# Start-up of the block: on-chip identity, first input block loaded in halves, first RMS norm with its mean factor folded into the gain broadcast

A Trainium2 kernel in Tile, reviewed for correctness before it was run.

## The reference

~~~python
import math
import jax, jax.numpy as jnp
from jax import lax
import numpy as np
D_MODEL = 1024
BATCH = 1
SEQ = 512
DEPTH = 1
GMLP_WIDTH = 512
GMLP_GROUPS = 4
GMLP_GROUP_DIM = GMLP_WIDTH // GMLP_GROUPS
CHUNK = 128
ATTN_PATTERNS = ((128, 1), (512, 4), (2048, 16))
N_ATTN_GROUPS = len(ATTN_PATTERNS)
HEADS_PER_GROUP = 4
HEAD_DIM = 128
ATTN_GROUP_WIDTH = HEADS_PER_GROUP * HEAD_DIM
ATTN_WIDTH = N_ATTN_GROUPS * ATTN_GROUP_WIDTH
ROPE_DIM = HEAD_DIM // 4
ROPE_THETA = 500000.0
N_BRANCHES = 2
D_FF = 4 * D_MODEL
D_IN = 2 * GMLP_WIDTH + 3 * ATTN_WIDTH + N_BRANCHES * D_MODEL
NORM_EPS = 1e-6
MASK_VALUE = -1e30
kernel_name = "hybrid_gmlp_dilated_attn_encoder_block"
def rms_norm(x, gain):
    xf = x.astype(jnp.float32)
    y = xf * lax.rsqrt(jnp.mean(xf * xf, axis=-1, keepdims=True) + NORM_EPS)
    return (y * gain.astype(jnp.float32)).astype(x.dtype)
def layer_norm(x, gain, bias):
    xf = x.astype(jnp.float32)
    mu = jnp.mean(xf, axis=-1, keepdims=True)
    var = jnp.mean(jnp.square(xf - mu), axis=-1, keepdims=True)
    y = (xf - mu) * lax.rsqrt(var + NORM_EPS)
    return (y * gain.astype(jnp.float32) + bias.astype(jnp.float32)).astype(x.dtype)
def partial_rope(t):
    S = t.shape[1]
    half = ROPE_DIM // 2
    inv_freq = ROPE_THETA ** (-jnp.arange(0, ROPE_DIM, 2, dtype=jnp.float32) / ROPE_DIM)
    ang = jnp.arange(S, dtype=jnp.float32)[:, None] * inv_freq[None, :]
    cos = jnp.cos(ang)[None, :, None, :]
    sin = jnp.sin(ang)[None, :, None, :]
    tf = t.astype(jnp.float32)
    x1, x2, rest = tf[..., :half], tf[..., half:ROPE_DIM], tf[..., ROPE_DIM:]
    out = jnp.concatenate([x1 * cos - x2 * sin, x2 * cos + x1 * sin, rest], axis=-1)
    return out.astype(t.dtype)
def dilated_window_attention(q, k, v, dilation, radius):
    B, S, H, Dh = q.shape
    L = S // dilation
    nb = -(-L // radius)
    Lp = nb * radius
    def strided(t):
        return t.astype(jnp.float32).reshape(B, L, dilation, H, Dh).transpose(0, 2, 1, 3, 4)
    qs, ks, vs = strided(q), strided(k), strided(v)
    qb = jnp.pad(qs, ((0, 0), (0, 0), (0, Lp - L), (0, 0), (0, 0))).reshape(B, dilation, nb, radius, H, Dh)
    def windows(t):
        tb = jnp.pad(t, ((0, 0), (0, 0), (radius, Lp - L + radius), (0, 0), (0, 0)))
        tb = tb.reshape(B, dilation, nb + 2, radius, H, Dh)
        return jnp.concatenate([tb[:, :, :-2], tb[:, :, 1:-1], tb[:, :, 2:]], axis=3)
    kw, vw = windows(ks), windows(vs)
    blk = jnp.arange(nb)[:, None, None]
    qpos = blk * radius + jnp.arange(radius)[None, :, None]
    kpos = blk * radius - radius + jnp.arange(3 * radius)[None, None, :]
    valid = (jnp.abs(qpos - kpos) <= radius) & (kpos >= 0) & (kpos < L)
    scale = 1.0 / math.sqrt(Dh)
    s = jnp.einsum('bdnqhe,bdnkhe->bdnhqk', qb, kw) * scale
    s = jnp.where(valid[None, None, :, None], s, MASK_VALUE)
    m = jnp.max(s, axis=-1, keepdims=True)
    p = jnp.exp(s - m)
    denom = jnp.sum(p, axis=-1, keepdims=True)
    o = jnp.einsum('bdnhqk,bdnkhe->bdnhqe', p, vw) / denom
    lse = (m + jnp.log(denom))[..., 0]
    o = o.transpose(0, 1, 2, 4, 3, 5).reshape(B, dilation, Lp, H, Dh)[:, :, :L]
    o = o.transpose(0, 2, 1, 3, 4).reshape(B, S, H, Dh)
    lse = lse.transpose(0, 1, 2, 4, 3).reshape(B, dilation, Lp, H)[:, :, :L]
    lse = lse.transpose(0, 2, 1, 3).reshape(B, S, H)
    return o, lse
def gmlp_spatial_gating(z, ln_gain, ln_bias, w_spatial, b_spatial):
    B, S, _ = z.shape
    u, v = z[..., :GMLP_WIDTH], z[..., GMLP_WIDTH:]
    v = layer_norm(v, ln_gain, ln_bias)
    v = v.reshape(B, S // CHUNK, CHUNK, GMLP_GROUPS, GMLP_GROUP_DIM)
    sv = jnp.einsum('bcsge,gts->bctge', v, w_spatial) + b_spatial.T[None, None, :, :, None]
    return u * sv.reshape(B, S, GMLP_WIDTH)
def setup_inputs(seed: int = 0) -> dict:
    key = jax.random.key(seed)
    ks = jax.random.split(key, 17)
    f32 = jnp.float32
    def nrm(k, shape, scale):
        return jax.random.normal(k, shape, f32) * scale
    def gain(k, shape):
        return 1.0 + 0.05 * jax.random.normal(k, shape, f32)
    return {
        "x": jax.random.normal(ks[0], (BATCH, SEQ, D_MODEL), f32),
        "norm_mix_pre": gain(ks[1], (DEPTH, D_MODEL)),
        "w_in": nrm(ks[2], (DEPTH, D_MODEL, D_IN), D_MODEL ** -0.5),
        "b_gate": nrm(ks[3], (DEPTH, N_BRANCHES * D_MODEL), 0.02),
        "ln_v_gain": gain(ks[4], (DEPTH, GMLP_WIDTH)),
        "ln_v_bias": nrm(ks[5], (DEPTH, GMLP_WIDTH), 0.02),
        "w_spatial": nrm(ks[6], (DEPTH, GMLP_GROUPS, CHUNK, CHUNK), CHUNK ** -0.5),
        "b_spatial": gain(ks[7], (DEPTH, GMLP_GROUPS, CHUNK)),
        "w_branch_a": nrm(ks[8], (DEPTH, GMLP_WIDTH, D_MODEL), GMLP_WIDTH ** -0.5),
        "w_branch_b": nrm(ks[9], (DEPTH, ATTN_GROUP_WIDTH, D_MODEL), ATTN_GROUP_WIDTH ** -0.5),
        "w_out": nrm(ks[10], (DEPTH, D_MODEL, D_MODEL), D_MODEL ** -0.5),
        "norm_mix_post": gain(ks[11], (DEPTH, D_MODEL)),
        "norm_mlp_pre": gain(ks[12], (DEPTH, D_MODEL)),
        "w_up": nrm(ks[13], (DEPTH, D_MODEL, D_FF), D_MODEL ** -0.5),
        "w_down": nrm(ks[14], (DEPTH, D_FF, D_MODEL), D_FF ** -0.5),
        "norm_mlp_post": gain(ks[15], (DEPTH, D_MODEL)),
    }
def reference(x, norm_mix_pre, w_in, b_gate, ln_v_gain, ln_v_bias, w_spatial, b_spatial,
              w_branch_a, w_branch_b, w_out, norm_mix_post, norm_mlp_pre, w_up, w_down,
              norm_mlp_post):
    B, S, D = x.shape
    split_points = list(np.cumsum([GMLP_WIDTH * 2, ATTN_WIDTH, ATTN_WIDTH, ATTN_WIDTH]))
    h = x
    for l in range(DEPTH):
        n = rms_norm(h, norm_mix_pre[l])
        proj = jnp.einsum('bsd,de->bse', n, w_in[l])
        z_gmlp, q, k, v, gates = jnp.split(proj, split_points, axis=-1)
        y_a = gmlp_spatial_gating(jax.nn.gelu(z_gmlp), ln_v_gain[l], ln_v_bias[l],
                                  w_spatial[l], b_spatial[l])
        n_heads = N_ATTN_GROUPS * HEADS_PER_GROUP
        q = partial_rope(q.reshape(B, S, n_heads, HEAD_DIM))
        k = partial_rope(k.reshape(B, S, n_heads, HEAD_DIM))
        v = v.reshape(B, S, n_heads, HEAD_DIM)
        outs, lses = [], []
        for g, (window, dilation) in enumerate(ATTN_PATTERNS):
            sl = slice(g * HEADS_PER_GROUP, (g + 1) * HEADS_PER_GROUP)
            o_g, lse_g = dilated_window_attention(q[:, :, sl], k[:, :, sl], v[:, :, sl],
                                                  dilation, window // (2 * dilation))
            outs.append(o_g)
            lses.append(lse_g)
        o_all = jnp.stack(outs, axis=0)
        w_mix = jax.nn.softmax(jnp.stack(lses, axis=0), axis=0)
        y_b = jnp.sum(w_mix[..., None] * o_all, axis=0).reshape(B, S, ATTN_GROUP_WIDTH).astype(h.dtype)
        g_all = jax.nn.sigmoid((gates + b_gate[l]).astype(jnp.float32)).astype(h.dtype)
        g_a, g_b = g_all[..., :D_MODEL], g_all[..., D_MODEL:]
        merged = (g_a * jnp.einsum('bse,ed->bsd', y_a, w_branch_a[l])
                  + g_b * jnp.einsum('bse,ed->bsd', y_b, w_branch_b[l]))
        mix_out = jnp.einsum('bsd,de->bse', merged, w_out[l])
        h = h + rms_norm(mix_out, norm_mix_post[l])
        n2 = rms_norm(h, norm_mlp_pre[l])
        hid = jnp.square(jax.nn.relu(jnp.einsum('bsd,df->bsf', n2, w_up[l])))
        mlp_out = jnp.einsum('bsf,fd->bsd', hid, w_down[l])
        h = h + rms_norm(mlp_out, norm_mlp_post[l])
    return h
_drawn_inputs = setup_inputs
def setup_inputs(seed=0):
    import zlib
    import numpy as np
    out = dict(_drawn_inputs(seed))
    spreads = {}
    factors = {'b_gate': 8.0, 'ln_v_bias': 5.045}
    for name, (base, spread) in spreads.items():
        noise = np.random.default_rng([zlib.crc32(name.encode()), seed]).standard_normal(out[name].shape)
        drawn = base * np.exp(spread * noise) if base else spread * noise
        out[name] = __import__('jax').numpy.asarray(drawn.astype(out[name].dtype))
    for name, factor in factors.items():
        out[name] = (out[name] * factor).astype(out[name].dtype)
    return out
~~~

## The kernel before

This version passed the check below.

Parts that the change does not touch are left out, as marked.

~~~python
import math
from contextlib import ExitStack, nullcontext
import numpy as np
import concourse.bass as bass
import concourse.tile as tile
from concourse import mybir
from concourse._compat import with_exitstack
F32 = mybir.dt.float32
F32R = mybir.dt.float32r
AF = mybir.ActivationFunctionType
ALU = mybir.AluOpType
PSUM = bass.MemoryType.PSUM
P = 128
S = 512
D = 1024
KD = D // P
FF = 4096
KF = FF // P
EPS = 1e-6
HD = 128
NH = 4
SCALE = 1.0 / math.sqrt(HD)
NEG = -1e30
GW = 512
COL_U, COL_V = 0, GW
COL_Q, COL_K, COL_VV, COL_G = 1024, 2560, 4096, 5632
ROT = 64
GELU_C = math.sqrt(2.0 / math.pi)
GELU_A = 0.044715
@with_exitstack
def block_kernel(ctx: ExitStack, tc: tile.TileContext, x, norm_mix_pre, w_in, b_gate, ln_v_gain, ln_v_bias,
                 w_spatial, b_spatial, w_branch_a, w_branch_b, w_out, norm_mix_post, norm_mlp_pre, w_up,
                 w_down, norm_mlp_post, ident_c, rope_c, mask_c, perm_c, out):
    nc = tc.nc
    x, out, w_in, w_up, w_down, w_out = x[0], out[0], w_in[0], w_up[0], w_down[0], w_out[0]
    w_branch_a, w_branch_b, w_spatial = w_branch_a[0], w_branch_b[0], w_spatial[0]
    def pool(stack, name, bufs=1, space=None, side=None):
        kw = {"side": side} if side else {}
        if space is not None:
            kw["space"] = space
        return stack.enter_context(tc.tile_pool(name=name, bufs=bufs, reuse_waits="tile", **kw))
    consts = pool(ctx, "consts")
    small = pool(ctx, "small", bufs=4)
    wstack = ExitStack()
    wpool = pool(wstack, "wpool", bufs=3)
    ident = consts.tile([P, P], F32, name="ident")
    cols = consts.tile([P, 32], F32, name="cols")
    neghalf = consts.tile([P, 2], F32, name="neghalf")
    onesq = consts.tile([P, P], F32, name="onesq")
    nc.gpsimd.memset(onesq, 1.0)
    nc.gpsimd.memset(neghalf, -0.5)
    warm = consts.tile([P, 2], F32, name="warm")
    def wload(shape, srcs, name):
        raw = wpool.tile([P] + shape, F32, name=name, tag="raw")
        for dst, src in srcs(raw):
            nc.sync.dma_start(dst, src)
        return raw
    def wsplit(raw, pl=None, bufs=None, tag="w", sub=None):
        pl = pl or wpool
        shape = list(raw.shape)
        hi = pl.tile(shape, F32R, name="hi", tag=tag + "hi", bufs=bufs)
        lo = pl.tile(shape, F32R, name="lo", tag=tag + "lo", bufs=bufs)
# ... lines 63 to 68 left out
    def mm3(ps, a, b, start, stop):
        (ah, al), (bh, bl) = a, b
        nc.tensor.matmul(ps, ah, bh, start=start, stop=False)
        nc.tensor.matmul(ps, ah, bl, start=False, stop=False)
        return nc.tensor.matmul(ps, al, bh, start=False, stop=stop)
    def rstd_of(ss, mult, eps=EPS):
        t = small.tile([P, 1], F32, name="rs_in")
        nc.vector.tensor_scalar(t, ss[:, 0:1], mult, eps, op0=ALU.mult, op1=ALU.add)
        for k in range(1, ss.shape[1]):
            t2 = small.tile([P, 1], F32, name="rs_in2")
            nc.vector.scalar_tensor_tensor(t2, ss[:, k:k + 1], mult, t, op0=ALU.mult, op1=ALU.add)
            t = t2
        r = small.tile([P, 1], F32, name="rs_out")
        nc.gpsimd.tensor_tensor(r, t, neghalf[:, :1], op=ALU.pow)
        return r
    def spacer(stack, nbytes, name, side="right"):
        t = pool(stack, name, side=side).tile([P, nbytes // 4], F32, name=name)
        nc.gpsimd.memset(t, 0.0)
    spacer(ctx, 32, "edge")
    right = ExitStack()
    npool = pool(right, "npool", side="right")
    nh = npool.tile([P, KD, S + ROT], F32R, name="nh")
    nl = npool.tile([P, KD, S + ROT], F32R, name="nl")
    spacer(right, 224, "sedge")
    spool = pool(right, "spool", bufs=4, side="right")
    nmov = {n: spool.tile([P, 2, KD // 2, 256], F32R, name="nt") for n in (6, 5, 7, 4)}
    spacer(right, 32, "redge")
    front = ExitStack()
    psA = pool(front, "psA", space=PSUM)
    nat = slice(ROT, ROT + S)
    attn = ExitStack()
    vst = ExitStack()
# ... lines 101 to 104 left out
    start = ExitStack()
    xpool = pool(start, "xpool", bufs=2)
    w0pool = pool(start, "w0pool", bufs=KD)
    blocks = [1, 2, 3, 0]
    w0 = []
    def load_w0(i):
        raw = xpool.tile([P, 2, GW], F32, name="w0raw", bufs=4)
        nc.sync.dma_start(raw, w_in[i * 256:(i + 1) * 256, COL_VV:COL_VV + GW].rearrange("(k p) c -> p k c", p=P))
        return raw
    def load_x(b):
        xt = xpool.tile([P, D], F32, name="xt", bufs=4)
        if b:
            nc.sync.dma_start(xt, x[b * P - ROT:(b + 1) * P - ROT])
        else:
            nc.sync.dma_start(xt[:ROT], x[S - ROT:])
            nc.sync.dma_start(xt[ROT:], x[:ROT])
        return xt
    grow = xpool.tile([P, D], F32, name="grow", bufs=1)
    nc.vector.memset(grow[:96], 0.0)
    nc.scalar.dma_start(grow[96:97], norm_mix_pre)
    xts = [load_x(blocks[0])]
    nc.gpsimd.dma_start(ident, ident_c)
    w0raw = [load_w0(0), load_w0(1)]
    xts.append(load_x(blocks[1]))
    w0raw += [load_w0(2), load_w0(3)]
    xts.append(load_x(blocks[2]))
    xts.append(load_x(blocks[3]))
    nc.scalar.activation(warm, neghalf, AF.Square)
    for _ in range(3):
        idle = psA.tile([P, P], F32, name="idle", tag="acc", bufs=4)
        spun = nc.tensor.matmul(idle, onesq, onesq, start=True, stop=True)
    pgain = []
    for hf in range(2):
        pgn = psA.tile([P, 512], F32, name="pgn", tag=("y", "T")[hf])
        with tc.issue_after(spun.ins):
            spun = nc.tensor.matmul(pgn, onesq[:97], grow[:97, hf * 512:(hf + 1) * 512], start=True, stop=True)
        pgain.append(pgn)
    idle = psA.tile([P, P], F32, name="idle", tag="acc", bufs=4)
    with tc.issue_after(spun.ins):
        spun = nc.tensor.matmul(idle, onesq, onesq, start=True, stop=True)
    def square_x(b, xt):
        junk = xpool.tile([P, D], F32, name="junk", bufs=1)
        ss = small.tile([P, 2], F32, name="ss")
        for hf in range(2):
            hs = slice(hf * 512, (hf + 1) * 512)
            if hf and b == blocks[0]:
                nc.vector.tensor_tensor_reduce(junk[:, hs], xt[:, hs], xt[:, hs], 1.0, 0.0, ALU.mult, ALU.add, ss[:, 1:2])
            else:
                sq = nc.scalar.activation(junk[:, hs], xt[:, hs], AF.Square, accum_out=ss[:, hf:hf + 1])
        return rstd_of(ss, 1.0 / D), sq
    first_low = []
    def norm_x(b, xt, r):
        xn = xpool.tile([P, D], F32, name="xn")
        for q in range(2):
            hs = slice(q * 512, (q + 1) * 512)
            scaled = nc.vector.scalar_tensor_tensor(xn[:, hs], xt[:, hs], r, pgain[q], op0=ALU.mult, op1=ALU.mult)
            pt = psA.tile([P, 4, P], F32, name="pt", tag="S", bufs=2)
            with tc.issue_after(spun.ins):
                for j in range(4):
                    turned = nc.tensor.transpose(pt[:, j], xn[:, (4 * q + j) * P:(4 * q + j + 1) * P], ident)
            ks, sl = slice(4 * q, 4 * q + 4), slice(b * P, (b + 1) * P)
            hi = nc.scalar.activation(nh[:, ks, sl], pt, AF.Copy)
            lo = nc.vector.tensor_tensor(nl[:, ks, sl], pt, nh[:, ks, sl].bitcast(F32), op=ALU.subtract)
            first_low.append(lo)
        if b == 0:
            nc.scalar.activation(nh[:, :, S:], nh[:, :, :ROT].bitcast(F32), AF.Copy)
            nc.vector.tensor_copy(nl[:, :, S:], nl[:, :, :ROT].bitcast(F32))
        return scaled, hi, lo, turned
    def split_w0(k):
        raw = w0raw[k // 2][:, k % 2]
        hi = w0pool.tile([P, GW], F32R, name="w0hi")
        lo = w0pool.tile([P, GW], F32R, name="w0lo")
        ins = nc.scalar.activation(hi, raw, AF.Copy)
        (nc.gpsimd if k in (5, 6) else nc.vector).tensor_tensor(lo, raw, hi.bitcast(F32), op=ALU.subtract)
        w0.append((hi, lo))
        return ins
    rs = {0: square_x(blocks[0], xts[0])[0]}
    scaled, hi, lo, _ = norm_x(blocks[0], xts[0], rs[0])
    with tc.issue_after(scaled.ins):
        split_w0(0)
        with tc.issue_after(first_low[0].ins):
            split_w0(1)
    with tc.issue_after(hi.ins):
        for k in range(2, 4):
            ins = split_w0(k)
        with tc.issue_after(ins.ins):
            rs[1], sq = square_x(blocks[1], xts[1])
        with tc.issue_after(sq.ins):
            for k in range(4, KD):
                ins = split_w0(k)
    for i in range(4):
        if i + 1 < 4:
            _, hi, lo, turned = norm_x(blocks[i + 1], xts[i + 1], rs[i + 1])
        if i == 0:
            with tc.issue_after(hi.ins):
                for j in (2, 3):
                    rs[j], _ = square_x(blocks[j], xts[j])
        b = blocks[i]
        pv = psA.tile([P, GW], F32, name="pv", tag="acc", bufs=4)
        for k in range(KD):
            sl = slice(b * P, (b + 1) * P)
            with tc.issue_after(turned.ins) if i == 1 and k >= 6 else nullcontext():
                mm3(pv, (nh[:, k, sl], nl[:, k, sl]), w0[k], k == 0, k == KD - 1)
        t = vtmp.tile([P, 2, GW], F32R, name="v0", bufs=2)
        split_into(t[:, 0], t[:, 1], pv)
        nc.gpsimd.dma_start(v0d[:, :, b], t)
    start.close()
    def slabs(wap, c0, nk, ncol, kper):
        for k0 in range(0, nk, kper):
            yield k0, wload([kper, ncol], lambda r: [(r, wap[k0 * P:(k0 + kper) * P, c0:c0 + ncol].rearrange("(k p) c -> p k c", p=P))], "slab")
    def token_major(c0, stationary, evac, half_way=None):
        accs = [psA.tile([P, 512], F32, name="pv", tag="acc", bufs=4) for _ in range(4)]
        for k0, raw in slabs(w_in, c0, KD, 512, 4):
            if k0 and half_way:
                half_way()
            for j in range(0, 4, 2):
# ... lines 221 to 227 left out
    KH = KD // 2
    A, B = slice(0, 256), slice(256, 512)
    nhn, nln = nh[:, :, nat], nl[:, :, nat]
    def four_sums():
        with ExitStack() as st:
            f = pool(st, "fpool").tile([P, KD, S], F32, name="nf")
# ... lines 234 to 246 left out
    for g in range(2):
        def ev(r, ps, g=g):
            t = vtmp.tile([P, GW], F32, name="v12", bufs=4)
            if r % 2:
                nc.vector.tensor_copy(t, ps)
            else:
                nc.scalar.activation(t, ps, AF.Copy)
            nc.gpsimd.dma_start(v12d[g, r * P:(r + 1) * P], t)
        with tc.issue_after(hi.ins), tc.issue_after(lo.ins):
            token_major(COL_VV + (g + 1) * GW, lambda n, k, r: n[:, k, ROT + r * P:ROT + (r + 1) * P], ev)
        if g == 0:
            four_sums()
    vst.close()
    def feature_tile(wh, wl, nk, mh, ml, tag="acc"):
        ps = psA.tile([P, S], F32, name="pf", tag=tag, bufs={"acc": 4, "S": 2, "T": 1, "y": 1}[tag])
        for k in range(nk):
            mm3(ps, (wh[:, k], wl[:, k]), (mh[:, k], ml[:, k]), k == 0, k == nk - 1)
        return ps
    def fcols(wap, c0, nk, n, raw=None):
        return wap[:, c0:c0 + n].rearrange("(k p) c -> p k c", p=P)
    vpool = pool(attn, "vpool")
# ... lines 268 to 270 left out
    def load_v(h):
        hs = slice(h * HD, (h + 1) * HD)
        v0, v12 = vpool.tile([P, 2, 4, HD], F32R, name="v0s"), vpool.tile([P, 2, 4, HD], F32, name="v12s")
        nc.gpsimd.dma_start(v0.rearrange("p a b c -> p (a b) c"), v0d[:, :, :, hs].rearrange("p a b c -> p (a b) c"))
        for g in range(2):
            nc.gpsimd.dma_start(v12[:, g], v12d[g, :, hs].rearrange("(l r) c -> l r c", r=4))
        heads[h] = v0, v12
    gmlp = pool(attn, "gmlp")
    rows = gmlp.tile([32, P], F32, name="rows")
    wsp = gmlp.tile([P, 4, P], F32, name="wsp")
    proj = ExitStack()
    apool = pool(proj, "apool")
    rope = apool.tile([P, 2, S], F32, name="rope")
    masks = apool.tile([P, 6, P], F32, name="masks")
    nc.gpsimd.dma_start(rope, rope_c.rearrange("a p s -> p a s"))
    nc.gpsimd.dma_start(masks, mask_c.rearrange("m p c -> p m c"))
    perm = apool.tile([P, 2 * P + 8], F32, name="perm")
    nc.gpsimd.dma_start(perm, perm_c)
    for i, (vec, n) in enumerate(((b_gate, 16), (ln_v_gain, 4), (ln_v_bias, 4), (norm_mlp_pre, 8))):
        o = (0, 16, 20, 24)[i]
        nc.gpsimd.dma_start(rows[o:o + n], vec[0].rearrange("(a p) -> a p", p=P))
    nc.gpsimd.dma_start(wsp, w_spatial.rearrange("g t s -> t g s"))
    by_r = perm[:, 2 * P:2 * P + 4].unsqueeze(1).unsqueeze(1)
    by_c = perm[:, 2 * P + 4:2 * P + 8].unsqueeze(1).unsqueeze(3)
    def seven(raw, sums, split2, split1):
        raw = raw.rearrange("p (j h) (r c) -> p j (h r) c", h=2, r=2)
# ... lines 297 to 306 left out
    def product(n, ps, w, moving, first):
        (wh, wl), (bh, bl) = w[n], moving[n]
        for j in range(KH):
            for i, (a, b) in enumerate(((wh, bh), (wh, bl), (wl, bh))):
                nc.tensor.matmul(ps, a[:, j], b[:, j], start=first and not (j or i), stop=(j == KH - 1 and i == 2), skip_group_check=True)
    def seven_pairs(n, weights, moving, banks, snap, two, rows, evac, after):
        tail = None
        for i in range(n):
            c2, c1 = rows(i)
            w = weights(i)
            Y, Z, X = banks()
# ... lines 318 to 339 left out
    def split1(src, tag, pl=qkpool):
        hl = pl.tile([P, 2, KH, P], F32R, name=tag)
        split_into(hl[:, 0], hl[:, 1], src)
        return hl[:, 0], hl[:, 1]
    def wsum():
        return wpool.tile([P, KH, 4, P], F32, name="s", tag="raw")
    def seven_qk(raw, g, c2, c1):
        w = seven(raw.rearrange("p k r c -> p k (r c)"), wsum, wsplit, split1)
        Y, Z, X = [psA.tile([P, 512], F32, name="pg", tag="acc", bufs=4)[:, A] for _ in range(3)]
        if g:
            view = lambda ps: ps.rearrange("p (l r) -> p r l", r=4)
            half = lambda d, i: d.rearrange("p (r h l) -> p h r l", r=4, h=2)[:, i]
            snap = lambda nm: qkpool.tile([P, 4, 64], F32, name=nm)
        else:
            view = lambda ps: ps
            half = lambda d, i: d[:, (A, B)[i]]
            snap = lambda nm: qkpool.tile([P, 4, 64], F32, name=nm).rearrange("p r l -> p (r l)")
# ... lines 357 to 360 left out
        while behind and not g:
            tc.add_manual_dep(behind.pop().ins, taken.ins.name, mybir.DependencyInfo(mybir.DependencyClass.NoSync, mybir.DependencyReason.DATA), reason="issue_after")
# ... lines 363 to 377 left out
    def rotate(st, tiles, r0):
        rows = slice(r0, r0 + 32 * len(tiles))
        sw = apool.tile([P, S], F32, name="sw")
        nc.vector.stream_shuffle(sw[rows], st[rows], [(i + 16) % 32 for i in range(32)])
        nc.vector.tensor_tensor(st[rows], st[rows], rope[rows, 0], op=ALU.mult)
        nc.vector.tensor_tensor(sw[rows], sw[rows], rope[rows, 1], op=ALU.mult)
        nc.vector.tensor_tensor(st[rows], st[rows], sw[rows], op=ALU.add)
        return [nc.scalar.activation(d[0:32], st[r0 + 32 * i:r0 + 32 * i + 32], AF.Copy) for i, d in enumerate(tiles)]
    def project_qk(h):
        got, tiles, r0 = {}, [], 0
        load_v(h) if not h else None
        st = apool.tile([P, S], F32, name="st", bufs=2)
        for g in range(3):
            if g == 2:
                st, tiles, r0 = apool.tile([P, S], F32, name="st", bufs=2), [], 64
# ... lines 393 to 397 left out
            pair = [apool.tile([P, S], F32, name=f"{nm}{g}") for nm in "qk"]
            by_seven = g < 2 or h == NH - 1
            if by_seven:
                seven_qk(raw, g, *pair)
            for j, d in enumerate(pair):
                i = r0 + 32 * len(tiles)
                if by_seven:
# ... lines 405 to 412 left out
            if g:
                back = rotate(st, tiles, r0)
                if g == 1 and h == NH - 2:
                    behind.extend(back[2:])
            if g == 1:
                scores_a(h, split_qk(tiles[:2]))
        scores_b(h, got)
    def split_qk(tiles):
        got = {}
        for nm, t in zip("qk", tiles):
            w = S if nm == "q" else S + P
            o = 0 if nm == "q" else ROT
            hi = apool.tile([P, w], F32R, name=f"{nm}0h")
            lo = apool.tile([P, w], F32R, name=f"{nm}0l")
            split_into(hi[:, o:o + S], lo[:, o:o + S], t)
            if nm == "k":
                for z, y in ((hi, nc.scalar), (lo, nc.vector)):
                    zf = z.bitcast(F32)
                    for dst, src in ((z[:, 0:ROT], zf[:, S:S + ROT]), (z[:, S + ROT:], zf[:, ROT:2 * ROT])):
                        if y is nc.scalar:
                            y.activation(dst, src, AF.Copy)
# ... lines 434 to 441 left out
    def softmax_tile(h, ab, i, ps, mask):
        mx = stat[h, "m", ab]
        p = ppool.tile([P, 2, P], F32, name="p")
        nc.vector.tensor_tensor_reduce(p, ps, mask, 1.0, -3.0e38, ALU.add, ALU.max, mx[:, i:i + 1])
        nm = small.tile([P, 1], F32, name="nm", bufs=8)
        nc.vector.tensor_scalar(nm, mx[:, i:i + 1], -SCALE, None, op0=ALU.mult)
        nc.scalar.activation(p, p, AF.Exp, bias=nm, scale=SCALE, accum_out=stat[h, "d", ab][:, i:i + 1])
        probs[h, ab, i] = p
    def scores_b(h, got):
        md = small.tile([P, 2, 4], F32, name="mdb", bufs=2)
        stat[h, "md", "b"], stat[h, "m", "b"], stat[h, "d", "b"] = md, md[:, 0], md[:, 1]
        for r2 in range(2):
            ps = psA.tile([P, 2, 2, P], F32, name="psb", tag="S", bufs=2)
            for rr in range(2):
                r = 2 * r2 + rr
                for g in (1, 2):
                    nc.tensor.matmul(ps[:, rr, g - 1], got["q", g][:, r], got["k", g][:, r], start=True, stop=True)
            for rr in range(2):
                softmax_tile(h, "b", 2 * r2 + rr, ps[:, rr], masks[:, 4:6])
    def scores_a(h, got):
        md = small.tile([P, 2, 4], F32, name="mda", bufs=2)
        stat[h, "md", "a"], stat[h, "m", "a"], stat[h, "d", "a"] = md, md[:, 0], md[:, 1]
        (qh, ql), (kh, kl) = got["q", 0], got["k", 0]
        for c2 in range(2):
            ps = psA.tile([P, 2, 2, P], F32, name="psa", tag="S", bufs=2)
            for cc in range(2):
                c = 2 * c2 + cc
                qs, ks = slice(c * P, (c + 1) * P), slice(c * P, c * P + 2 * P)
                mm3(ps[:, cc], (qh[:, qs], ql[:, qs]), (kh[:, ks], kl[:, ks]), True, True)
            for cc in range(2):
                c = 2 * c2 + cc
                m = (masks[:, 0:3:2], masks[:, 1:3], masks[:, 1:3], masks[:, 1:4:2])[c]
                softmax_tile(h, "a", c, ps[:, cc], m)
    def mix(h):
        mda, mdb = stat[h, "md", "a"], stat[h, "md", "b"]
        shape = [P, 2, 4, 4]
        xa = small.tile(shape, F32, name="xa", bufs=2)
        nc.vector.tensor_tensor(xa, mda.unsqueeze(3).to_broadcast(shape), by_r.to_broadcast(shape), op=ALU.mult)
        bank = {"tag": "S", "bufs": 2} if h == NH - 1 else {"tag": "T"}
        pp = psA.tile(shape, F32, name="pp", **bank)
        nc.tensor.matmul(pp, perm[:, 0:P], xa, start=True, stop=True)
        xb = small.tile(shape, F32, name="xb", bufs=2)
        nc.vector.tensor_tensor(xb, pp, by_c.to_broadcast(shape), op=ALU.mult)
        mab = small.tile([P, 2, 4], F32, name="mab", bufs=2)
        nc.vector.tensor_reduce(mab, xb.rearrange("p m c r -> p m r c"), axis=mybir.AxisListType.X, op=ALU.add)
        big = small.tile([P, 4], F32, name="big", bufs=2)
        nc.vector.tensor_tensor(big, mab[:, 0], mdb[:, 0], op=ALU.max)
        e = small.tile([P, 2, 4], F32, name="e", bufs=2)
# ... lines 490 to 492 left out
        z = small.tile([P, 2, 4], F32, name="z", bufs=2)
# ... lines 494 to 497 left out
        cf = small.tile([P, 2, 4], F32, name="cf", bufs=2)
# ... lines 499 to 501 left out
        xc = small.tile(sq, F32, name="xc", bufs=2)
        nc.vector.tensor_tensor(xc, cf[:, 0:1].unsqueeze(2).to_broadcast(sq), by_c.to_broadcast(sq), op=ALU.mult)
        pc = psA.tile(sq, F32, name="pc", **bank)
        nc.tensor.matmul(pc, perm[:, P:2 * P], xc, start=True, stop=True)
        xd = small.tile(sq, F32, name="xd", bufs=2)
        nc.vector.tensor_tensor(xd, pc, by_r.to_broadcast(sq), op=ALU.mult)
        ca = small.tile([P, 4], F32, name="ca", bufs=2)
# ... lines 509 to 521 left out
    def attend_steps(h, tag="T", nb=1):
        v0, v12 = heads[h]
        py = psA.tile([P, S], F32, name="py", tag="y")
        pta_h, pta_l = [], []
        for k2 in range(2):
            pt = psA.tile([P, 2, 2, P], F32, name="pt", tag=tag, bufs=nb)
# ... lines 528 to 535 left out
            hi = ppool.tile([P, 2, 2, P], F32R, name="ptah", bufs=2)
            lo = ppool.tile([P, 2, 2, P], F32R, name="ptal", bufs=2)
# ... lines 538 to 542 left out
        def turn_b(r2):
            pt = psA.tile([P, 2, 2, P], F32, name="pt", tag=tag, bufs=nb)
# ... lines 545 to 547 left out
            t = ppool.tile([P, 2, 2, P], F32, name="ptb", bufs=2)
# ... lines 549 to 573 left out
        else:
            t = ypool.tile([P, 2, S], F32R, name="yb")
# ... lines 576 to 582 left out
    ybh = cpool.tile([P, NH, S], F32R, name="ybh")
    ybl = cpool.tile([P, NH, S], F32R, name="ybl")
# ... lines 585 to 588 left out
    yah = yapool.tile([P, 4, S], F32R, name="yah")
    yal = yapool.tile([P, 4, S], F32R, name="yal")
    gst = ExitStack()
    gpool = pool(gst, "gpool", side="right")
    sbias = gpool.tile([P, 4, P], F32, name="sbias")
    nc.gpsimd.dma_start(sbias.rearrange("p g t -> p (g t)"), b_spatial.rearrange("o g t -> o (g t)").to_broadcast([P, 4 * P]))
    def gelu2(ps, dst):
        t = gpool.tile([P, S], F32, name="gt", bufs=2)
# ... lines 597 to 600 left out
    wst = gpool.tile([P, 4, P], F32, name="wst")
    def spatial_weights():
        pt = psA.tile([P, 32], F32, name="ptr", tag="acc", bufs=4)
        nc.tensor.transpose(pt, rows, ident[:32, :32])
        nc.vector.tensor_copy(cols, pt)
        pt = psA.tile([P, 4, P], F32, name="pt", tag="acc", bufs=4)
# ... lines 607 to 609 left out
        pt = psA.tile([P, 4, P], F32, name="prs", tag="acc", bufs=4)
# ... lines 611 to 613 left out
    vln = gpool.tile([P, 4, GW], F32, name="vln")
    normed = []
    def evac_v(c, ps):
        v = vln[:, c]
        gelu2(ps, v)
        st6 = small.tile([P, 6], F32, name="st6")
        nc.vector.bn_stats(st6, v)
        mv = small.tile([P, 2], F32, name="mv")
# ... lines 622 to 627 left out
    for g2 in range(2):
        raw = wload([KD, 2 * P], lambda r: [(r, fcols(w_in, COL_U + g2 * 2 * P, KD, 2 * P))], "uw")
        for j in range(2):
            g = 2 * g2 + j
            wh, wl = wsplit(raw[:, :, j * P:(j + 1) * P], sub=nc.gpsimd)
            ps = psA.tile([P, S], F32, name="pf", tag="acc" if g else "T", bufs=4 if g else 1)
# ... lines 634 to 639 left out
            u = gpool.tile([P, S], F32, name="u", bufs=2)
# ... lines 641 to 644 left out
            pg = psA.tile([P, 4, P], F32, name="pg", tag="acc", bufs=4)
            for c in range(4):
                nc.tensor.matmul(pg[:, c], vln[:, c, g * P:(g + 1) * P], wst[:, g], start=True, stop=True)
            t = gpool.tile([P, 4, P], F32, name="sv")
# ... lines 649 to 655 left out
    mh = mpool.tile([P, KD, S], F32R, name="mh")
    ml = mpool.tile([P, KD, S], F32R, name="ml")
# ... lines 658 to 661 left out
    GSTD = 1
# ... lines 663 to 673 left out
    def gate_rows(i):
        d = i + GSTD
        gs[d] = gapool.tile([P, 2, S], F32, name="gs")
        return gs[d][:, 0], gs[d][:, 1]
    def gate_raw(d):
        raw = wload([KD, 2, P], lambda r: [(r[:, :, 1 - br], fcols(w_in, COL_G + br * D + d * P, KD, P)) for br in range(2)], "gw")
        rawb[d] = gapool.tile([P, 2, 4, P], F32, name="bw")
# ... lines 681 to 687 left out
    def gate_banks():
        return [psA.tile([P, 512], F32, name="pg" + tag, tag=tag, bufs=nb)[:, A] for tag, nb in (("acc", 4), ("acc", 4), ("S", 2))]
# ... lines 690 to 697 left out
    def branches(d):
        g = gs.pop(d)
        for br in (1, 0):
            bhl = gapool.tile([P, 2, 4, P], F32R, name=f"b{br}")
# ... lines 702 to 714 left out
    seven_pairs(KD - GSTD, gate_weights, nmov, gate_banks, lambda nm, nb: gapool.tile([P, 256], F32, name=nm, bufs=nb), 1,
# ... lines 716 to 729 left out
    gain = hpool.tile([P, D], F32, name="gain", bufs=1)
# ... lines 731 to 733 left out
    KH = KD // 2
    def n2_tile():
        return n2pool.tile([P, KH, 256], F32R, name="n2", tag="n2")
# ... lines 737 to 739 left out
    n2f = fpool.tile([P, KD, S], F32, name="n2f")
    def all_banks():
        return [[psB.tile([P, 512], F32, name="pd", tag=tg, bufs=4) for _ in range(2)] for tg in ("tp", "tp", "acc", "acc")]
    def post_norm(pss, gain, ys, dst, res, junk):
        ss = small.tile([P, 2], F32, name="ss2")
# ... lines 745 to 753 left out
    accs = [[psB.tile([P, 512], F32, name="pd", tag=tg, bufs=4) for _ in range(2)] for tg in ("acc",) * 4]
# ... lines 755 to 760 left out
    for j in range(2):
        hl = prepool.tile([P, 2, KD, P], F32R, name="pre", tag="pre")
# ... lines 763 to 767 left out
    def turn(t):
        ts_ = slice(t * P, (t + 1) * P)
        xn = xns.pop(t)
        for q in range(2):
            pt = psB.tile([P, 4, P], F32, name="pt2", tag="tp", bufs=4)
# ... lines 773 to 785 left out
    for t in range(4):
        ts_ = slice(t * P, (t + 1) * P)
        h2 = hpool.tile([P, D], F32, name="h2")
# ... lines 789 to 797 left out
        xn = ypool.tile([P, D], F32, name="xn2")
# ... lines 799 to 801 left out
        ss = small.tile([P, 2], F32, name="ss")
# ... lines 803 to 808 left out
    for w in early:
        stds.append((psB.tile([P, S], F32, name="pu", tag="acc", bufs=4), *w))
# ... lines 811 to 820 left out
    def split_back(src, shape):
        hl = wback.tile([P, 2] + shape, F32R, name="hl", tag="hl")
# ... lines 823 to 833 left out
    hid.append(hida.tile([P, 8, S], F32, name="hid"))
    def raw_up(i):
        raw = (third if i > 1 and i % 3 == 1 else wback).tile([P, KD, 2 * P], F32, name="upw", tag="raw", bufs=1 if i > 1 and i % 3 == 1 else 2)
        nc.sync.dma_start(raw, fcols(w_up, i * 2 * P, KD, 2 * P))
        return raw
    NSTD = 2
    for i in range(1, NSTD):
        raw = raw_up(i)
        for j in range(2):
            wh, wl = split_back(raw[:, :, j * P:(j + 1) * P], [KD, P])
            stds.append((psB.tile([P, S], F32, name="pu", tag="acc", bufs=4), wh, wl))
            up_half(*stds[-1], 0)
    for f, (ps, wh, wl) in enumerate(stds):
        up_half(ps, wh, wl, 1)
        nc.scalar.activation(hid_of(f), ps, AF.Relu)
        if f % 2:
            nc.scalar.activation(hid[0][:, f - 1:f + 1], hid[0][:, f - 1:f + 1], AF.Square)
    pst.close()
    spacer(up, 32, "tedge", "left")
# ... lines 853 to 855 left out
    A, B = slice(0, 256), slice(256, 512)
    with tc.issue_after(turned.ins):
# ... lines 858 to 862 left out
        for nm, src in ((2, fo[:, :, B]), (1, fe[:, :, A]), (3, fe[:, :, B]), (4, fo[:, :, A])):
            nt[nm] = [n2_tile() if nm == 4 else tpool.tile([P, KH, 256], F32R, name="nt", tag="nt") for _ in range(2)]
# ... lines 865 to 869 left out
    def prep(i):
        raw = raw_up(i).rearrange("p (j h) (r c) -> p j (h r) c", h=2, r=2)
        s = upool.tile([P, KH, 4, P], F32, name="s", bufs=1)
# ... lines 873 to 877 left out
    def prep_rest(i, raw, s, ar_first):
        ar = split_back(raw[:, :, 1:3], [KH, 2, P]) if ar_first else None
        nc.vector.tensor_tensor(s[:, :, 3], s[:, :, 2], raw[:, :, 1], op=ALU.add)
        s12 = split_back(s[:, :, 2:4], [KH, 2, P])
        ar = ar or split_back(raw[:, :, 1:3], [KH, 2, P])
        a12 = [upool.tile([P, KH, P], F32R, name="a12" + z) for z in "hl"]
# ... lines 884 to 890 left out
    def product(n, ps, w, first):
        (wh, wl), (bh, bl) = w[n], moving[n]
        for j in range(KH):
            for m, (a, b) in enumerate(((wh, bh), (wh, bl), (wl, bh))):
                ins = nc.tensor.matmul(ps, a[:, j], b[:, j], start=first and not (j or m), stop=(j == KH - 1 and m == 2), skip_group_check=True)
        return ins
    def half_bank(tag):
        return psB.tile([P, 512], F32, name="p" + tag, tag=tag, bufs=4)[:, :256]
    def snap(name, bufs=1):
        return upool.tile([P, 256], F32, name=name, bufs=bufs)
    tail = None
    for i in range(NSTD, KF // 2):
        f = 2 * i
        if f % 8 == 0:
            hid.append((hida if f < 24 else hidb).tile([P, 8, S], F32, name="hid"))
        c2, c1 = hid_of(f), hid_of(f + 1)
        w = prep(i)
        Y, Z, X = half_bank("acc"), half_bank("acc"), half_bank("tp")
        product(6, Y, w, True)
        both = tail()[1] if tail else None
        product(1, X, w, True)
        p1, z5, u2 = snap("p1", 2), snap("z5"), snap("u2")
        taken = nc.scalar.activation(p1, X, AF.Copy)
        if both is not None:
            with tc.issue_after(taken.ins):
                nc.scalar.activation(both, both, AF.Square)
            form_next(both[:1, 0, :1], 2 if i in (6, 9, 12) else 1)
        joins[i] = nc.vector.tensor_tensor(u2, Y, p1, op=ALU.add)
# ... lines 919 to 940 left out
    gain = n2pool.tile([P, D], F32, name="gain3", tag="n2")
    nc.gpsimd.dma_start(gain, norm_mlp_post.to_broadcast([P, D]))
    accs = all_banks()
    X, W, Y, Z = [[accs[t][hf].rearrange("p (b d) -> p b d", d=256) for t in ts]
                  for ts, hf in (((0, 1), 0), ((0, 1), 1), ((2, 3), 0), ((2, 3), 1))]
    tsl = [slice(t * P, (t + 1) * P) for t in range(4)]
    NC = len(hid)
    def raw_down():
        return wback.tile([P, 2, D], F32, name="dnw", tag="raw", bufs=2).rearrange("p a (b d) -> p (a b) d", d=512)
    def block(c, h, hf):
        raw = raw_down()
        loads.append(nc.sync.dma_start(raw, w7[c, h, :, :, halves[hf]]))
        return raw
    loads = []
    def formed(c):
        raw = raw_down()
        nc.sync.dma_start(raw, t1d[c])
        return raw
    def pairs(raw):
        return [raw[:, 2 * i:2 * i + 2] for i in range(2)]
    def h_split(src, first=False):
        hl = (d0pool if first else dpool).tile([P, 2, 4, 256], F32R, name="hhl", tag="hhl")
# ... lines 963 to 969 left out
    def acc3(ps, a, b, start, stop):
        (ah, al), (bh, bl) = a, b
        nc.tensor.matmul(ps, ah, bh, start=start, stop=False, skip_group_check=True)
        nc.tensor.matmul(ps, ah, bl, start=False, stop=False, skip_group_check=True)
        return nc.tensor.matmul(ps, al, bh, start=False, stop=stop, skip_group_check=True)
    def run(ps, c, fresh, h, w):
        hh, hl = h
        for j in range(4):
            wh, wl = w[j // 2]
            for t in range(2):
                acc3(ps[t], (hh[:, j, tsl[t]], hl[:, j, tsl[t]]), (wh[:, j % 2], wl[:, j % 2]),
                     fresh and c == 0 and j == 0, c == NC - 1 and j == 3)
    blk = [h.rearrange("p (j h) s -> p j h s", h=2) for h in hid]
    a11, a12, a21, a22 = [[b[:, :, h, z * 256:z * 256 + 256] for b in blk] for z in range(2) for h in range(2)]
    for c in range(NC):
# ... lines 985 to 992 left out
        if c == 1:
            nc.scalar.activation(both, both, AF.Square)
    big = sumpool.tile([P, 4 * NC - 4, 512], F32, name="tsum")
    tsum = [[big[:, 4 * c:4 * c + 4]] for c in range(NC - 1)]
    tsum.append([n2pool.tile([P, 2, 512], F32, name="tend", tag="n2") for _ in range(2)])
    tpart = [pairs(tsum[c][0]) for c in range(NC - 1)] + [tsum[-1]]
    def each_part(c):
        n = 4 // len(tsum[c])
        return [(part, slice(n * i, n * i + n)) for i, part in enumerate(tsum[c])]
    def add_block(c, h, hf):
        for part, js in each_part(c):
            nc.gpsimd.dma_start(part, w7[c, h, :, js, halves[hf]], accum_op=ALU.add)
    s2 = []
    def first_sums(c, after):
        with tc.issue_after(after.ins):
            nc.vector.tensor_tensor(a21[c], a11[c], a21[c], op=ALU.subtract)
        s2.append(n2pool.tile([P, 4, 256], F32, name="s2", tag="n2"))
# ... lines 1010 to 1012 left out
    for c in range(NC):
        run(Z, c, True, h_split(a12[c]), w_split(pairs(block(c, 1, 0))))
        for part, js in each_part(c):
            with tc.issue_after(loads[-1].ins):
                nc.sync.dma_start(part, t3d[c, :, js])
        if c in (1, 2):
            first_sums(c + 1, lows[-1])
    def weighed(src, dst, hf, sq):
        nc.scalar.activation(junk, src, AF.Square, accum_out=sq)
        if dst is not None:
            nc.vector.tensor_tensor(dst, src, gains[hf], op=ALU.mult)
    gains = [gain[:, h].rearrange("p (b d) -> p b d", d=256) for h in halves]
    sums = [small.tile([P, 2], F32, name="ss2") for _ in range(4)]
    c11 = n2pool.tile([P, 2, 512], F32, name="c11", tag="n2").rearrange("p t (b d) -> p t b d", d=256)
# ... lines 1027 to 1035 left out
    quads = [[q[:, 2 * i:2 * i + 2] for i in range(2)] for q in a21]
    m, r12, r22, (junk, _) = quads
    for c in range(NC):
        run(W, c, True, h_split(a12[c]), w_split(pairs(block(c, 1, 1))))
# ... lines 1040 to 1055 left out
    rows = [n2pool.tile([P, D], F32, name="h2", tag="n2") for _ in range(4)]
    for t in range(4):
        nc.sync.dma_start(rows[t], h2d[tsl[t]])
    def rstd(t):
        return rstd_of(sums[t], 1.0 / D)
    def row_out(t, r, part, hf, b0=0, nb=2, eng=nc.sync):
        cols = slice(512 * hf + 256 * b0, 512 * hf + 256 * (b0 + nb))
        o = rows[t][:, cols]
        ob = o.rearrange("p (b d) -> p b d", d=256)
# ... lines 1065 to 1079 left out
    with tc.issue_after(wlows[-1].ins):
        for i in range(2):
            row_out(i, ready[i], c11[:, i], 0)
            row_out(i, ready[i], r12[i], 1)
    final = None
    for t in range(2):
        with tc.issue_after(final.ins) if final else nullcontext():
            for j in range(4):
                wh, wl = w[j // 2]
                final = acc3(Y[t], (hh[:, j, tsl[t]], hl[:, j, tsl[t]]), (wh[:, j % 2], wl[:, j % 2]), False, j == 3)
        weighed(Y[t], None, 0, sums[2 + t][:, 1:2])
        r = rstd(2 + t)
        nc.vector.tensor_tensor(m[t], Y[t], gains[0], op=ALU.mult)
        row_out(2 + t, r, r22[t], 1, eng=nc.scalar if t else nc.sync)
        if t:
            row_out(3, r, m[1], 0, 0, 1)
# ... lines 1096 to 1100 left out
_INS = ["x", "norm_mix_pre", "w_in", "b_gate", "ln_v_gain", "ln_v_bias", "w_spatial", "b_spatial", "w_branch_a",
        "w_branch_b", "w_out", "norm_mix_post", "norm_mlp_pre", "w_up", "w_down", "norm_mlp_post"]
def _constants():
    half = 16
    inv = (np.float32(500000.0) ** (-np.arange(0, 32, 2, dtype=np.float32) / np.float32(32))).astype(np.float32)
    ang = np.arange(S, dtype=np.float32)[:, None] * inv[None, :]
    cos, sin = np.cos(ang).astype(np.float32).T, np.sin(ang).astype(np.float32).T
    rope = np.stack([np.concatenate([cos, cos]), np.concatenate([-sin, sin])]).astype(np.float32)
    by_residue = rope.reshape(2, 32, S // 4, 4).transpose(0, 1, 3, 2).reshape(2, 32, S)
    rope = np.concatenate([rope, rope, by_residue, by_residue], axis=1)
    i = np.arange(P)[:, None]
    j = np.arange(P)[None, :]
    lo = i <= j
    hi = j <= i
    valid = [lo & (j >= ROT), lo, hi, hi & (j < ROT), np.abs(i - j) <= 64, (i - j) % 4 == 0]
    masks = np.stack([np.where(v, np.float32(0), np.float32(NEG)) for v in valid]).astype(np.float32)
    sel = (j // 4 == i % 32).astype(np.float32)
    by = [(np.arange(P)[:, None] % 4 == np.arange(4)[None, :]), (np.arange(P)[:, None] // 32 == np.arange(4)[None, :])]
    perm = np.concatenate([sel.T, sel] + [b.astype(np.float32) for b in by], axis=1).astype(np.float32)
    return {"ident_c": np.eye(P, dtype=np.float32), "rope_c": rope, "mask_c": masks, "perm_c": perm}
def kernel(**inputs):
    import concourse.bacc as _bacc
    from concourse.bass_utils import run_bass_kernel_spmd as _run
    nc = _bacc.Bacc("TRN2", target_bir_lowering=False, num_devices=1, dynamic_dma_scratch_size=8192)
    arrays, args = {}, []
    for name, a in [(n, inputs[n]) for n in _INS] + list(_constants().items()):
        a = np.ascontiguousarray(a)
        arrays[f"in_{name}_dram"] = a
        args.append(nc.dram_tensor(f"in_{name}_dram", a.shape, mybir.dt.from_np(a.dtype), kind="ExternalInput").ap())
    args.append(nc.dram_tensor("out_0_dram", (1, S, D), F32, kind="ExternalOutput").ap())
# ... lines 1131 to 1135 left out
~~~

## The change

The change shortens the time before the first matmuls. The identity is built on GpSimd instead of being loaded, and the first x block arrives as two half-width DMAs so that squaring can begin on the first half. The 1/D of the mean moves into the gain broadcast: `onesq` holds sqrt(1024) = 32 while the gain is spread over partitions, so rstd becomes (sum + D·eps)^-0.5 with one less Vector step, and `onesq` goes back to 1.0 afterwards. Squaring of the first block is shared between Vector and Scalar, and more idle matmuls keep TensorE busy until real work arrives.

~~~diff
--- before.py
+++ after.py
@@ -26,12 +26,13 @@
 COL_Q, COL_K, COL_VV, COL_G = 1024, 2560, 4096, 5632
 ROT = 64
 GELU_C = math.sqrt(2.0 / math.pi)
 GELU_A = 0.044715
+ROOT_D = 32.0
 @with_exitstack
 def block_kernel(ctx: ExitStack, tc: tile.TileContext, x, norm_mix_pre, w_in, b_gate, ln_v_gain, ln_v_bias,
                  w_spatial, b_spatial, w_branch_a, w_branch_b, w_out, norm_mix_post, norm_mlp_pre, w_up,
-                 w_down, norm_mlp_post, ident_c, rope_c, mask_c, perm_c, out):
+                 w_down, norm_mlp_post, rope_c, mask_c, perm_c, out):
     nc = tc.nc
     x, out, w_in, w_up, w_down, w_out = x[0], out[0], w_in[0], w_up[0], w_down[0], w_out[0]
     w_branch_a, w_branch_b, w_spatial = w_branch_a[0], w_branch_b[0], w_spatial[0]
     def pool(stack, name, bufs=1, space=None, side=None):
@@ -46,10 +47,12 @@
     ident = consts.tile([P, P], F32, name="ident")
     cols = consts.tile([P, 32], F32, name="cols")
     neghalf = consts.tile([P, 2], F32, name="neghalf")
     onesq = consts.tile([P, P], F32, name="onesq")
-    nc.gpsimd.memset(onesq, 1.0)
+    nc.gpsimd.memset(onesq, ROOT_D)
     nc.gpsimd.memset(neghalf, -0.5)
+    nc.gpsimd.memset(ident, 0.0)
+    nc.gpsimd.affine_select(ident, ident, [[-1, P]], ALU.not_equal, 1.0, base=0, channel_multiplier=1)
     warm = consts.tile([P, 2], F32, name="warm")
     def wload(shape, srcs, name):
         raw = wpool.tile([P] + shape, F32, name=name, tag="raw")
         for dst, src in srcs(raw):
@@ -112,9 +115,12 @@
         nc.sync.dma_start(raw, w_in[i * 256:(i + 1) * 256, COL_VV:COL_VV + GW].rearrange("(k p) c -> p k c", p=P))
         return raw
     def load_x(b):
         xt = xpool.tile([P, D], F32, name="xt", bufs=4)
-        if b:
+        if b == blocks[0]:
+            for hs in (slice(0, 512), slice(512, D)):
+                nc.sync.dma_start(xt[:, hs], x[b * P - ROT:(b + 1) * P - ROT, hs])
+        elif b:
             nc.sync.dma_start(xt, x[b * P - ROT:(b + 1) * P - ROT])
         else:
             nc.sync.dma_start(xt[:ROT], x[S - ROT:])
             nc.sync.dma_start(xt[ROT:], x[:ROT])
@@ -122,37 +128,48 @@
     grow = xpool.tile([P, D], F32, name="grow", bufs=1)
     nc.vector.memset(grow[:96], 0.0)
     nc.scalar.dma_start(grow[96:97], norm_mix_pre)
     xts = [load_x(blocks[0])]
-    nc.gpsimd.dma_start(ident, ident_c)
     w0raw = [load_w0(0), load_w0(1)]
     xts.append(load_x(blocks[1]))
     w0raw += [load_w0(2), load_w0(3)]
     xts.append(load_x(blocks[2]))
     xts.append(load_x(blocks[3]))
     nc.scalar.activation(warm, neghalf, AF.Square)
-    for _ in range(3):
-        idle = psA.tile([P, P], F32, name="idle", tag="acc", bufs=4)
+    for i in range(5):
+        idle = idle if i > 2 else psA.tile([P, P], F32, name="idle", tag="acc", bufs=4)
         spun = nc.tensor.matmul(idle, onesq, onesq, start=True, stop=True)
     pgain = []
     for hf in range(2):
         pgn = psA.tile([P, 512], F32, name="pgn", tag=("y", "T")[hf])
         with tc.issue_after(spun.ins):
             spun = nc.tensor.matmul(pgn, onesq[:97], grow[:97, hf * 512:(hf + 1) * 512], start=True, stop=True)
         pgain.append(pgn)
     idle = psA.tile([P, P], F32, name="idle", tag="acc", bufs=4)
-    with tc.issue_after(spun.ins):
-        spun = nc.tensor.matmul(idle, onesq, onesq, start=True, stop=True)
-    def square_x(b, xt):
+    for _ in range(3):
+        with tc.issue_after(spun.ins):
+            spun = nc.tensor.matmul(idle, onesq, onesq, start=True, stop=True)
+    def scaled_rstd(a, c, b):
+        t = small.tile([P, 1], F32, name="rs_in")
+        nc.vector.scalar_tensor_tensor(t, a, c, b, op0=ALU.add, op1=ALU.add)
+        r = small.tile([P, 1], F32, name="rs_out")
+        nc.gpsimd.tensor_tensor(r, t, neghalf[:, :1], op=ALU.pow)
+        return r
+    def square_first(xt):
+        junk = xpool.tile([P, D], F32, name="junk", bufs=1)
+        ss = small.tile([P, 4], F32, name="ss")
+        for i, hs in enumerate((slice(0, 512), slice(512, 768))):
+            nc.vector.tensor_tensor_reduce(junk[:, hs], xt[:, hs], xt[:, hs], 1.0, 0.0, ALU.mult, ALU.add, ss[:, i:i + 1])
+        nc.gpsimd.tensor_scalar(ss[:, 3:4], ss[:, 0:1], D * EPS, None, op0=ALU.add)
+        nc.scalar.activation(junk[:, 768:], xt[:, 768:], AF.Square, accum_out=ss[:, 2:3])
+        return scaled_rstd(ss[:, 1:2], ss[:, 3:4], ss[:, 2:3])
+    def square_x(xt):
         junk = xpool.tile([P, D], F32, name="junk", bufs=1)
         ss = small.tile([P, 2], F32, name="ss")
         for hf in range(2):
             hs = slice(hf * 512, (hf + 1) * 512)
-            if hf and b == blocks[0]:
-                nc.vector.tensor_tensor_reduce(junk[:, hs], xt[:, hs], xt[:, hs], 1.0, 0.0, ALU.mult, ALU.add, ss[:, 1:2])
-            else:
-                sq = nc.scalar.activation(junk[:, hs], xt[:, hs], AF.Square, accum_out=ss[:, hf:hf + 1])
-        return rstd_of(ss, 1.0 / D), sq
+            sq = nc.scalar.activation(junk[:, hs], xt[:, hs], AF.Square, accum_out=ss[:, hf:hf + 1])
+        return scaled_rstd(ss[:, 0:1], D * EPS, ss[:, 1:2]), sq
     first_low = []
     def norm_x(b, xt, r):
         xn = xpool.tile([P, D], F32, name="xn")
         for q in range(2):
@@ -177,9 +194,9 @@
         ins = nc.scalar.activation(hi, raw, AF.Copy)
         (nc.gpsimd if k in (5, 6) else nc.vector).tensor_tensor(lo, raw, hi.bitcast(F32), op=ALU.subtract)
         w0.append((hi, lo))
         return ins
-    rs = {0: square_x(blocks[0], xts[0])[0]}
+    rs = {0: square_first(xts[0])}
     scaled, hi, lo, _ = norm_x(blocks[0], xts[0], rs[0])
     with tc.issue_after(scaled.ins):
         split_w0(0)
         with tc.issue_after(first_low[0].ins):
@@ -187,9 +204,9 @@
     with tc.issue_after(hi.ins):
         for k in range(2, 4):
             ins = split_w0(k)
         with tc.issue_after(ins.ins):
-            rs[1], sq = square_x(blocks[1], xts[1])
+            rs[1], sq = square_x(xts[1])
         with tc.issue_after(sq.ins):
             for k in range(4, KD):
                 ins = split_w0(k)
     for i in range(4):
@@ -197,9 +214,9 @@
             _, hi, lo, turned = norm_x(blocks[i + 1], xts[i + 1], rs[i + 1])
         if i == 0:
             with tc.issue_after(hi.ins):
                 for j in (2, 3):
-                    rs[j], _ = square_x(blocks[j], xts[j])
+                    rs[j], _ = square_x(xts[j])
         b = blocks[i]
         pv = psA.tile([P, GW], F32, name="pv", tag="acc", bufs=4)
         for k in range(KD):
             sl = slice(b * P, (b + 1) * P)
@@ -208,8 +225,9 @@
         t = vtmp.tile([P, 2, GW], F32R, name="v0", bufs=2)
         split_into(t[:, 0], t[:, 1], pv)
         nc.gpsimd.dma_start(v0d[:, :, b], t)
     start.close()
+    nc.gpsimd.memset(onesq, 1.0)
     def slabs(wap, c0, nk, ncol, kper):
         for k0 in range(0, nk, kper):
             yield k0, wload([kper, ncol], lambda r: [(r, wap[k0 * P:(k0 + kper) * P, c0:c0 + ncol].rearrange("(k p) c -> p k c", p=P))], "slab")
     def token_major(c0, stationary, evac, half_way=None):
@@ -1116,9 +1134,9 @@
     masks = np.stack([np.where(v, np.float32(0), np.float32(NEG)) for v in valid]).astype(np.float32)
     sel = (j // 4 == i % 32).astype(np.float32)
     by = [(np.arange(P)[:, None] % 4 == np.arange(4)[None, :]), (np.arange(P)[:, None] // 32 == np.arange(4)[None, :])]
     perm = np.concatenate([sel.T, sel] + [b.astype(np.float32) for b in by], axis=1).astype(np.float32)
-    return {"ident_c": np.eye(P, dtype=np.float32), "rope_c": rope, "mask_c": masks, "perm_c": perm}
+    return {"rope_c": rope, "mask_c": masks, "perm_c": perm}
 def kernel(**inputs):
     import concourse.bacc as _bacc
     from concourse.bass_utils import run_bass_kernel_spmd as _run
     nc = _bacc.Bacc("TRN2", target_bir_lowering=False, num_devices=1, dynamic_dma_scratch_size=8192)
~~~

## The check

The check is the build for the chip, then a run in the instruction-level simulator with its race detector on. The run must end, and the outputs must be finite and agree with the reference within bounds. The ways it can end:

A. it passes
B. a data race: two accesses to the same memory (SBUF, PSUM or DRAM) that nothing orders, a PSUM bank conflict among them
C. a semaphore race: a wait that different increments can meet, or an increment or clear that is not ordered with a wait and can change what the wait sees
D. deadlock or hang: instructions wait on each other for ever, whether the build finds the cycle, the simulator stops, or the run times out
E. NaN or inf turns up in an output or on the way
F. wrong values: finite, but they differ from the reference by more than the check allows
G. a read of memory that was never written or still holds another tile's data, or an access out of bounds
H. the build refuses the kernel: no space, an operand or instruction that the hardware rules do not allow, or a check of the builder such as low-precision accumulation
I. the chip stops the program with an error

## The review, before the run

**`onesq`, two values over its life.** This is the riskiest edit, since a constant becomes mutable.
- GpSimd writes 32.0 first. TensorE reads it in the five idle matmuls, the two `pgn` matmuls and the three trailing idle ones.
- `nc.gpsimd.memset(onesq, 1.0)` stands after `start.close()`. Tile orders it after those reads (WAR) and before any later reader (RAW).
- The later reader is in omitted lines, most likely the `prs` row sums in `spatial_weights`. That code is traced long after the reset. The few omitted lines between the two memsets hold `split_into` and pool set-up, where a use of `onesq` would be out of place.

**Algebra.** Before: (ss/1024 + 1e-6)^-0.5 · g. Now: (ss + 0.001024)^-0.5 · 32g. Since 32/sqrt(ss + 1024·eps) = 1/sqrt(ss/1024 + eps), the two are equal. Scaling by 32 is exact in fp32. `grow[:96]` is zero and row 96 holds the gain, so `pgn` is exactly 32·gain. `pgain` is read in `norm_x` for all four blocks, and all four now take their `r` from `scaled_rstd`. `rstd_of` keeps its old meaning for the later norms, which use their own gains.

**`square_first`.** The column ranges 0:512, 512:768 and 768:1024 cover the row once. They accumulate into `ss` columns 0, 1 and 2, and GpSimd writes column 3 as column 0 + D·EPS. `scaled_rstd(ss[:, 1:2], ss[:, 3:4], ss[:, 2:3])` gives s1 + (s0 + D·eps) + s2, so each partial sum counts once. Every column is written before it is read. Vector, Scalar and GpSimd write disjoint columns of `ss`, and Vector and Scalar disjoint ranges of `junk`; Tile tracks the reads. All Vector SBUF inputs start at partition 0, so the cross-quadrant hang condition does not arise.

**Slots.** The tag `ss` now mixes [P,4] and [P,2]. Slots are sized to the largest, and 16 bytes still fits one 32-byte padded unit, so `small` does not grow. Four `rs_out` tiles fit four buffers, as before. `junk` with `bufs=1` is released after all its writers, before the next block's squares.

**PSUM idle tiles.** `idle = idle if i > 2 else psA.tile(...)` allocates at i = 0, 1, 2 and rewrites the third tile at i = 3, 4; `idle` is not evaluated before it is bound. With the trailing tile that is four `acc` tiles for four buffers. The rewrites are TensorE after TensorE in order, with `start=True`. The values are 128·32·32 = 131072, finite and never read. The first `pv` reuses a bank after its idle matmul. The new `issue_after` edges form a forward chain, so no cycle appears.

**Identity.** memset 0, then `affine_select` with index p − j and `not_equal`: off-diagonal keeps 0 and the diagonal takes the fill 1.0. Each GpSimd core reads only the partitions it wrote itself, and Tile orders the pair anyway. The transposes wait on GpSimd now rather than on a DMA.

**Loads.** `blocks[0]` is 1, so rows 64:192 are fetched in two 512-column pieces that fill `xt`. The wrapped `else` branch still serves block 0.

**Arguments.** `ident_c` leaves both the signature and `_constants()`. The remaining order rope, mask, perm matches. All three remaining `square_x` calls dropped the block argument.

**Builder rules.** `nc.gpsimd.tensor_scalar` with an immediate and `None` follows the form used on Vector. `scalar_tensor_tensor` already takes an AP scalar in `norm_x`. No GpSimd operand lies in PSUM.

**Least trusted:** the positional call `nc.gpsimd.affine_select(ident, ident, [[-1, P]], ALU.not_equal, 1.0, base=0, channel_multiplier=1)`. Its argument order and keep/fill sense are not shown elsewhere in the code. A slip would be a build refusal or grossly wrong transposes. Second is an unseen reader of `onesq`.

Chances: A 91%, B 1%, C 1%, D 1%, E 1%, F 2%, G 1%, H 2%, I 0%.
Forecast: A.

## The result

The version passed the check. It also gave the right result on a Trainium2 chip.

## Which parts matter

Each of these was run through the same check:

- the change without its part at lines 50 to 116 (from `nc.gpsimd.memset(onesq, 1.0)`) of the kernel before: was refused by the build ("  line 1144, in kernel: with tile.TileContext(nc, schedule_with_timeline_sim=True) as tc:")

## Why

The check passed, and the result on a Trainium2 chip was right. Where the explanation goes beyond that, it is a reading of the code.

**The factor 32 and the divisor move together.** `nc.gpsimd.memset(onesq, ROOT_D)` makes the broadcast matmul on `onesq[:97]` and `grow[:97, ...]` deliver 32 times the gain. `grow[:96]` is zeroed and row 96 holds the gain, so no other row adds to the sum. `scaled_rstd` leaves out the division by 1024, and its callers hand it `D * EPS`, alone or already added to a partial sum. Since 32 / sqrt(ss + 1024·eps) equals 1 / sqrt(ss / 1024 + eps), `norm_x` sees the same product as before, up to rounding.

All four blocks take their `r` from `scaled_rstd`, and `rstd_of` stays as it was for the later norms. A block left on `rstd_of` would have been finite but 32 times too large after the norm (not run). `EPS` without the factor D would be wrong in principle, but with these inputs it changes a sum of about 1024 by about 0.001, which the check might not notice (not run).

**`onesq` returns to 1.0 after its last scaled reader.** The reset stands after `start.close()`. The idle and `pgn` matmuls are traced before it, so Tile makes the memset wait for those reads and makes later readers wait for the memset. Put before the `pgn` matmuls, the reset would have made `pgain` 32 times too small. Left out, it would have scaled any later reader (both not run). No later reader is printed; any is in lines left out.

**`ident` has a new single source.** `nc.gpsimd.memset(ident, 0.0)` and the `affine_select` after it replace the removed `nc.gpsimd.dma_start(ident, ident_c)`. The index p − j is nonzero off the diagonal, so zeros stay there and 1.0 fills the diagonal. Tile orders memset, select and transposes through the tile.

The one partial run bears on this. Taking out the edit at lines 50 to 116 of the kernel before restores the unit `onesq`, drops both writes of `ident` and undoes the half-width load, while the DMA from `ident_c` stays removed. `ident` then has readers and no writer, and the build refused the kernel. The tool text printed names only the `TileContext` line, so this cause is the likely one rather than a reported one. The run shows that the rest of the change does not build without this group of edits. It does not test the scale or the load alone.

**The split first square.** The ranges 0:512, 512:768 and 768:1024 cover the row once, and columns 0, 1 and 2 of `ss` receive them. GpSimd forms column 3 from column 0, and the call `scaled_rstd(ss[:, 1:2], ss[:, 3:4], ss[:, 2:3])` counts each part once. Passing column 0 in place of column 3 would have dropped only the eps. Passing both, column 0 taking the place of column 1 or 2, would have counted the first half twice and lost a quarter (neither run). The x pieces 0:512 and 512:1024 are both written before they are read, because each reader depends on its piece through `xt`.

**The idle matmuls.** `idle = idle if i > 2 else psA.tile(...)` takes three `acc` tiles in five trips, and the trailing one makes four for four buffers. The rewrites are TensorE after TensorE with `start=True`. Each value is 128·32·32 = 131072, finite and not read in the code shown.

**Not settled:** the exact reason for the refusal, the readers of `onesq` in omitted lines, and whether the kernel became faster.

## On a chip

The version also gave the right result on a Trainium2 chip, so for this kernel the main question a simulator pass leaves open has been answered; that rests on the stated result. Nothing shown says whether the extra idle matmuls or the split load save time on the chip. The TensorE page of the Trainium skill says the clock gate's activity window runs freely, so the effect of warm-up matmuls may vary from run to run.

## The review in hindsight

The forecast was right. The deciding step was the pairing of the two scale changes: "Since 32/sqrt(ss + 1024·eps) = 1/sqrt(ss/1024 + eps), the two are equal", together with the check that all four blocks take their `r` from `scaled_rstd`. Without that second check the algebra alone would not have ruled out wrong values.

The life of `onesq` was traced in code order, with the readers before the reset named and the reader after it only inferred from lines left out. What the review could not see it named as a remaining risk.

The place trusted least, the positional `affine_select` call, proved sound: the build accepted it and the values were right. Low trust was reasonable there, since no other call of it is printed.

One dependency was noticed only in halves. The review saw that `ident` is built on GpSimd and that `ident_c` left the arguments, but did not state that these edits stand or fall together. The partial run shows that the edit at those lines cannot be dropped alone. This did not affect the forecast.

## What to carry to other kernels

When a constant factor is moved from one operand into another, list every producer and every consumer of both, and check that each path changed together, the eps term included. When a constant tile is given another value for a while, place its reset after the last reader of the temporary value and before the next reader in code order; Tile then orders the accesses. When a load is replaced by on-chip construction, treat the removal and the new writes as one edit: here the build refused the version that kept the removal without the part containing the writes.
